# Expert bias rows for slim and narrow jobs: one row per quadrant by DMA, then a VectorE shuffle spreads it

A Trainium2 kernel in raw Bass, reviewed for correctness before it was run.

## The reference

~~~python
import math
import jax, jax.numpy as jnp
from jax import lax
import numpy as np
D_MODEL = 1024
BATCH = 1
SEQ = 1024
DEPTH = 1
HEAD_DIM = 64
CONV_WIDTH = D_MODEL // 2
CONV_K = 3
N_Q_HEADS = (D_MODEL // 2) // HEAD_DIM
N_KV_HEADS = 2
Q_PER_KV = N_Q_HEADS // N_KV_HEADS
ATTN_WIDTH = N_Q_HEADS * HEAD_DIM
KV_WIDTH = N_KV_HEADS * HEAD_DIM
MIX_WIDTH = CONV_WIDTH + ATTN_WIDTH
IN_WIDTH = 3 * CONV_WIDTH + ATTN_WIDTH + 2 * KV_WIDTH
WINDOW = 128
BLOCK = 128
N_BUCKETS = 32
MAX_DISTANCE = 128
N_EXPERTS = 32
TOP_K = 4
D_FF = D_MODEL
SWIGLU_LIMIT = 7.0
SWIGLU_ALPHA = 1.702
MOE_BLOCK = 128
EPS = 1e-5
kernel_name = "hymba_conv_swa_sink_t5_moe_block"
def rms_norm(x, g):
    xf = x.astype(jnp.float32)
    y = xf * lax.rsqrt(jnp.mean(xf * xf, axis=-1, keepdims=True) + EPS)
    return (y * g.astype(jnp.float32)).astype(x.dtype)
def t5_bucket(rel):
    n = jnp.maximum(rel, 0)
    max_exact = N_BUCKETS // 2
    nf = jnp.maximum(n, 1).astype(jnp.float32)
    large = max_exact + (jnp.log(nf / max_exact) / math.log(MAX_DISTANCE / max_exact)
                         * (N_BUCKETS - max_exact)).astype(jnp.int32)
    large = jnp.minimum(large, N_BUCKETS - 1)
    return jnp.where(n < max_exact, n, large)
def causal_short_conv(u, conv_w):
    S = u.shape[1]
    up = jnp.pad(u, ((0, 0), (CONV_K - 1, 0), (0, 0)))
    y = conv_w[CONV_K - 1] * up[:, CONV_K - 1:CONV_K - 1 + S]
    for j in range(CONV_K - 1):
        y = y + conv_w[j] * up[:, j:j + S]
    return y
def sliding_window_attention(q, k, v, sinks, rel_bias):
    B, S = q.shape[0], q.shape[1]
    nb = S // BLOCK
    qb = q.reshape(B, nb, BLOCK, N_KV_HEADS, Q_PER_KV, HEAD_DIM)
    def with_prev(t):
        tb = t.reshape(B, nb, BLOCK, N_KV_HEADS, HEAD_DIM)
        prev = jnp.pad(tb[:, :-1], ((0, 0), (1, 0), (0, 0), (0, 0), (0, 0)))
        return jnp.concatenate([prev, tb], axis=2)
    kw, vw = with_prev(k), with_prev(v)
    scores = jnp.einsum('bnqkgd,bnskd->bnkgqs', qb, kw,
                        preferred_element_type=jnp.float32) * (HEAD_DIM ** -0.5)
    qi = jnp.arange(BLOCK, dtype=jnp.int32)
    kj = jnp.arange(2 * BLOCK, dtype=jnp.int32)
    rel = qi[:, None] + BLOCK - kj[None, :]
    bias = rel_bias.astype(jnp.float32)[t5_bucket(rel)]
    bias = jnp.transpose(bias, (2, 0, 1)).reshape(N_KV_HEADS, Q_PER_KV, BLOCK, 2 * BLOCK)
    in_window = (rel >= 0) & (rel < WINDOW)
    key_pos = jnp.arange(nb, dtype=jnp.int32)[:, None] * BLOCK - BLOCK + kj[None, :]
    mask = in_window[None] & (key_pos >= 0)[:, None, :]
    logits = jnp.where(mask[None, :, None, None], scores + bias[None, None], -jnp.inf)
    sink = sinks.astype(jnp.float32).reshape(1, 1, N_KV_HEADS, Q_PER_KV, 1, 1)
    m = jnp.maximum(jnp.max(logits, axis=-1, keepdims=True), sink)
    p = jnp.exp(logits - m)
    denom = jnp.sum(p, axis=-1, keepdims=True) + jnp.exp(sink - m)
    out = jnp.einsum('bnkgqs,bnskd->bnqkgd', (p / denom).astype(v.dtype), vw)
    return out.reshape(B, S, ATTN_WIDTH)
def clamped_swiglu(hid):
    x_glu, x_lin = hid[..., ::2], hid[..., 1::2]
    x_glu = jnp.minimum(x_glu, SWIGLU_LIMIT)
    x_lin = jnp.clip(x_lin, -SWIGLU_LIMIT, SWIGLU_LIMIT)
    return x_glu * jax.nn.sigmoid(SWIGLU_ALPHA * x_glu) * (x_lin + 1.0)
def moe_ffn(h, w_router, b_router, w1, b1, w2, b2):
    T = h.shape[0]
    logits = jnp.matmul(h, w_router, preferred_element_type=jnp.float32) + b_router.astype(jnp.float32)
    top_vals, top_idx = lax.top_k(logits, TOP_K)
    gates = jax.nn.softmax(top_vals, axis=-1)
    e_flat = top_idx.reshape(-1).astype(jnp.int32)
    tok_flat = jnp.repeat(jnp.arange(T, dtype=jnp.int32), TOP_K)
    g_flat = gates.reshape(-1)
    order = jnp.argsort(e_flat, stable=True)
    e_s, tok_s, g_s = e_flat[order], tok_flat[order], g_flat[order]
    counts = jnp.bincount(e_flat, length=N_EXPERTS).astype(jnp.int32)
    starts = jnp.cumsum(counts) - counts
    padded = (counts + MOE_BLOCK - 1) // MOE_BLOCK * MOE_BLOCK
    pad_ends = jnp.cumsum(padded)
    pad_starts = pad_ends - padded
    dest = pad_starts[e_s] + (jnp.arange(T * TOP_K, dtype=jnp.int32) - starts[e_s])
    n_blocks = -(-(T * TOP_K + N_EXPERTS * MOE_BLOCK) // MOE_BLOCK)
    n_slots = n_blocks * MOE_BLOCK
    slot_tok = jnp.zeros((n_slots,), jnp.int32).at[dest].set(tok_s)
    slot_gate = jnp.zeros((n_slots,), jnp.float32).at[dest].set(g_s)
    block_start = jnp.arange(n_blocks, dtype=jnp.int32) * MOE_BLOCK
    block_expert = jnp.minimum(jnp.searchsorted(pad_ends, block_start, side='right'),
                               N_EXPERTS - 1).astype(jnp.int32)
    def expert_block(args):
        toks, gts, e = args
        xb = h[toks]
        hid = xb @ w1[e] + b1[e]
        yb = clamped_swiglu(hid) @ w2[e] + b2[e]
        return yb * gts[:, None].astype(yb.dtype)
    y_slots = lax.map(expert_block, (slot_tok.reshape(n_blocks, MOE_BLOCK),
                                     slot_gate.reshape(n_blocks, MOE_BLOCK), block_expert))
    y_slots = y_slots.reshape(n_slots, h.shape[-1])
    return jnp.zeros_like(h).at[slot_tok].add(y_slots.astype(h.dtype))
def setup_inputs(seed: int = 0) -> dict:
    key = jax.random.key(seed)
    ks = jax.random.split(key, 20)
    f32 = jnp.float32
    nrm = lambda k, shape, s: jax.random.normal(k, shape, f32) * s
    return {
        "x": nrm(ks[0], (BATCH, SEQ, D_MODEL), 1.0),
        "norm_mix": 1.0 + nrm(ks[1], (DEPTH, D_MODEL), 0.02),
        "w_in": nrm(ks[2], (DEPTH, D_MODEL, IN_WIDTH), D_MODEL ** -0.5),
        "b_in": nrm(ks[3], (DEPTH, IN_WIDTH), 0.02),
        "conv_w": nrm(ks[4], (DEPTH, CONV_K, CONV_WIDTH), CONV_K ** -0.5),
        "q_norm": 1.0 + nrm(ks[5], (DEPTH, HEAD_DIM), 0.02),
        "k_norm": 1.0 + nrm(ks[6], (DEPTH, HEAD_DIM), 0.02),
        "sinks": nrm(ks[7], (DEPTH, N_Q_HEADS), 1.0),
        "rel_bias": nrm(ks[8], (N_BUCKETS, N_Q_HEADS), 0.1),
        "out_norm_conv": 1.0 + nrm(ks[9], (DEPTH, CONV_WIDTH), 0.02),
        "out_norm_attn": 1.0 + nrm(ks[10], (DEPTH, ATTN_WIDTH), 0.02),
        "w_out": nrm(ks[11], (DEPTH, MIX_WIDTH, D_MODEL), MIX_WIDTH ** -0.5),
        "b_out": nrm(ks[12], (DEPTH, D_MODEL), 0.02),
        "norm_ffn": 1.0 + nrm(ks[13], (DEPTH, D_MODEL), 0.02),
        "w_router": nrm(ks[14], (DEPTH, D_MODEL, N_EXPERTS), D_MODEL ** -0.5),
        "b_router": nrm(ks[15], (DEPTH, N_EXPERTS), 0.01),
        "w1": nrm(ks[16], (DEPTH, N_EXPERTS, D_MODEL, 2 * D_FF), D_MODEL ** -0.5),
        "b1": nrm(ks[17], (DEPTH, N_EXPERTS, 2 * D_FF), 0.02),
        "w2": nrm(ks[18], (DEPTH, N_EXPERTS, D_FF, D_MODEL), D_FF ** -0.5),
        "b2": nrm(ks[19], (DEPTH, N_EXPERTS, D_MODEL), 0.02),
    }
def reference(x, norm_mix, w_in, b_in, conv_w, q_norm, k_norm, sinks, rel_bias,
              out_norm_conv, out_norm_attn, w_out, b_out, norm_ffn,
              w_router, b_router, w1, b1, w2, b2):
    B, S, D = x.shape
    cuts = [CONV_WIDTH, 2 * CONV_WIDTH, 3 * CONV_WIDTH, 3 * CONV_WIDTH + ATTN_WIDTH,
            3 * CONV_WIDTH + ATTN_WIDTH + KV_WIDTH]
    for l in range(DEPTH):
        h = rms_norm(x, norm_mix[l])
        proj = h @ w_in[l] + b_in[l]
        b_gate, c_gate, u, q, k, v = jnp.split(proj, cuts, axis=-1)
        y_conv = b_gate * causal_short_conv(c_gate * u, conv_w[l])
        q = rms_norm(q.reshape(B, S, N_Q_HEADS, HEAD_DIM), q_norm[l])
        k = rms_norm(k.reshape(B, S, N_KV_HEADS, HEAD_DIM), k_norm[l])
        v = v.reshape(B, S, N_KV_HEADS, HEAD_DIM)
        y_attn = sliding_window_attention(q, k, v, sinks[l], rel_bias)
        mix = jnp.concatenate([rms_norm(y_conv, out_norm_conv[l]),
                               rms_norm(y_attn, out_norm_attn[l])], axis=-1)
        x = x + mix @ w_out[l] + b_out[l]
        h2 = rms_norm(x, norm_ffn[l]).reshape(B * S, D)
        x = x + moe_ffn(h2, w_router[l], b_router[l], w1[l], b1[l], w2[l], b2[l]).reshape(B, S, D)
    return x
_drawn_inputs = setup_inputs
def setup_inputs(seed=0):
    import zlib
    import numpy as np
    out = dict(_drawn_inputs(seed))
    spreads = {}
    factors = {'sinks': 5.325, 'b1': 6.852, 'b2': 7.921}
    for name, (base, spread) in spreads.items():
        noise = np.random.default_rng([zlib.crc32(name.encode()), seed]).standard_normal(out[name].shape)
        drawn = base * np.exp(spread * noise) if base else spread * noise
        out[name] = __import__('jax').numpy.asarray(drawn.astype(out[name].dtype))
    for name, factor in factors.items():
        out[name] = (out[name] * factor).astype(out[name].dtype)
    return out
~~~

## The kernel before

This version passed the check below.

Parts that the change does not touch are left out, as marked.

~~~python
from contextlib import ExitStack
import numpy as np
import concourse.bass as bass
from concourse import mybir
ALU = mybir.AluOpType
ACT = mybir.ActivationFunctionType
F32 = mybir.dt.float32
BF16 = mybir.dt.bfloat16
I32 = mybir.dt.int32
U32 = mybir.dt.uint32
AX_X = mybir.AxisListType.X
P = 128
D = 1024
S = 1024
NB = S // P
KD = D // P
CW = 512
CC = CW // P
HD = 64
NH = 8
HALF = NH // 2
NKV = 2
AW = NH * HD
KVW = NKV * HD
QKV0 = 3 * CW
IN_W = 3 * CW + AW + 2 * KVW
NBUCKET = 32
MAX_DISTANCE = 128
NE = 32
TOP_K = 4
LIMIT = 7.0
ALPHA = 1.702
EPS = 1e-5
MASKED = -1e30
CAP = 256
SIZE_STEP = 8
SIZES = tuple(range(P, 209, SIZE_STEP)) + (CAP,)
TILE = 32
TILES = 3
SLIM = TILES * TILE
PIECES = 12
P1 = 8
LOADS = PIECES // 2
PW = 256
LW = 2 * PW
W1_LOADS = P1 // 2
Q = 32
RING = 6
REL_W = 384
C_ID, C_TRI, C_IOTA, C_ONES, C_E, C_PART, C_TOK, C_HOT = 0, 128, 256, 512, 640, 672, 673, 721
C_STACK = 689
C_MASK = C_HOT + REL_W
C_W = C_MASK + REL_W
def constants():
    c = np.zeros((P, C_W), np.float32)
    p = np.arange(P)
    c[:, C_ID:C_ID + P] = np.eye(P)
    c[:, C_TRI:C_TRI + P] = p[:, None] < p[None, :]
# ... lines 59 to 74 left out
class Event:
    def __init__(self, sem, unit=1, credit=0):
        self.sem, self.unit, self.credit = sem, unit, credit
    def of(self, t):
        n = t + (1 + self.credit)
        return n if self.unit == 1 else n * self.unit
class Rounds:
    def __init__(self, sem, per, credit=0):
# ... lines 83 to 99 left out
def mixer(nc, x_rows, out_rows, h2_rows, rel_rows, norm_mix, w_in, b_in, conv_w, q_norm, k_norm, sinks,
# ... lines 101 to 103 left out
    with ExitStack() as ctx:
        def sb(name, shape, dt=F32):
            return ctx.enter_context(nc.sbuf_tensor(name, shape, dt))
        def ps(name, shape):
            return ctx.enter_context(nc.psum_tensor(name, shape, F32))
        all_sems = []
        def sem(name):
            all_sems.append(ctx.enter_context(nc.semaphore(name)))
# ... lines 112 to 313 left out
        def _(sp):
# ... lines 315 to 317 left out
            for dst, src in early:
                sp.dma_start(dst, src).then_inc(early_loaded, 16)
            def load_conv_w(pair):
                for j in range(3):
                    part = slice(j * CW + 2 * pair * P, j * CW + 2 * (pair + 1) * P)
                    sp.dma_start(w_in_sb[:, :, part], w_rows[:, :, part]).then_inc(conv_w_loaded[pair], 16)
            for i in range(2):
                part = slice(i * KD // 2, (i + 1) * KD // 2)
                sp.dma_start(w_in_sb[:, part, QKV0:IN_W], w_rows[:, part, QKV0:IN_W]).then_inc(qkv_w_loaded[i], 16)
            sp.dma_start(b_qkv_row[:], b_in[0, QKV0:IN_W].partition_broadcast(P)).then_inc(qkv_b_loaded, 16)
            sp.dma_start(sink_row[:], sinks[0].partition_broadcast(P)).then_inc(sink_loaded, 16)
            load_conv_w(0)
            wait(sp, x_normed, 0)
# ... lines 331 to 337 left out
            for dst, src in late:
                sp.dma_start(dst, src).then_inc(late_loaded, 16)
            def load_block(n, rows):
                wait(sp, x_normed, n)
                sp.dma_start(x_in[:], rows).then_inc(x_loaded.sem, 16)
            def load_residual(t):
                wait(sp, x1_ready, t - 1)
                sp.dma_start(x_res[:], x_rows[bass.ds(t * P, P), :]).then_inc(res_loaded.sem, 16)
            with sp.Fori(1, NB - 1) as t:
                load_residual(t - 1)
# ... lines 348 to 351 left out
        def _(pool):
            for e in credited:
                pool.sem_inc(e.sem, e.unit * e.credit)
            nc.gpsimd.memset(minus_half[:], -0.5).then_inc(cleared, 1)
            nc.gpsimd.memset(before[:, 0, :], 0.0).then_inc(cleared, 1)
            nc.gpsimd.memset(v_keys[:], 0.0).then_inc(cleared, 1)
            nc.gpsimd.memset(kT[:], 0.0).then_inc(cleared, 1)
            nc.gpsimd.memset(conv_x[:], 0.0).then_inc(cleared, 1)
            pool.wait_ge(cleared, 5)
            def rsqrt(mean, t, src, dst, done):
                wait(pool, mean, t)
                nc.gpsimd.tensor_tensor(dst, src, minus_half[:, 0:src.shape[1]], ALU.pow).then_inc(done.sem, 1)
            rsqrt(x_mean, 0, ms_x, rstd_x, x_rstd)
            rsqrt(qk_mean, 0, ms_qk, rstd_qk, qk_rstd)
            pool.wait_ge(cst_loaded, 16)
            pool.wait_ge(vectors_ready, 1)
            pool.wait_ge(bias_loaded, 16)
            ones_row = cst[:, C_ONES:C_ONES + P].unsqueeze(1).broadcast_to([P, NH, P])
            nc.gpsimd.tensor_tensor(bias_prev[:], bias_all[:, :, 0:P], ones_row, ALU.mult).then_inc(bias_saved, 1)
# ... lines 371 to 415 left out
        def _(act):
# ... lines 417 to 419 left out
            def norm_x(n):
                wait(act, x_rstd, n)
                nc.scalar.activation(xn[:], x_in[:], ACT.Copy, scale=rstd_x).then_inc(x_normed.sem, 1)
            def scale_hT(n):
                wait(act, hT_raw, n - 1)
# ... lines 425 to 447 left out
            for dst, src in rows:
                act.dma_start(dst, src).then_inc(rows_loaded, 16)
            square_x(0)
            norm_x(0)
            act.wait_ge(rel_made, 1)
            act.dma_start(rel_rows, rel_row).then_inc(rel_stored, 16)
            act.wait_ge(vectors_ready, 1)
            nc.scalar.activation(q_scale_col[:], q_norm_col, ACT.Copy, scale=HD ** -0.5).then_inc(scale_made, 1)
            act.wait_ge(rel_stored, 16)
            act.wait_ge(cleared, 5)
            slanted = bass.AP(tensor=rel_rows.tensor, offset=0, ap=[[1, P], [REL_W, NH], [1, 2 * P]])
            act.dma_start(bias_all[:], slanted).then_inc(bias_loaded, 16)
            square_qk(0)
            act.wait_ge(scale_made, 1)
            act.wait_ge(cleared, 5)
            def one_block(t, more):
                if more:
# ... lines 465 to 471 left out
                nc.scalar.activation(qT[:, :, ::-1], ps_s[:, 0:512].rearrange("p (h q) -> p h q", h=NH // 2),
                                     ACT.Copy, scale=q_scale_col[:]).then_inc(qT_ready.sem, 1)
                add_u_bias(t, 1)
                if more:
# ... lines 476 to 492 left out
                nc.scalar.activation(h2[:], x1[:], ACT.Square, accum_out=ss_f).then_inc(x1_squared.sem, 1)
                act.dma_start(out_rows[bass.ds(t * P, P), :], x1[:]).then_inc(stored.sem, 16)
                wait(act, h2_ready, t)
                act.dma_start(h2_rows[bass.ds(t * P, P), :], h2[:]).then_inc(stored.sem, 16)
                for i in range(0 if more else 2):
                    wait(act, h2_turned[i], 0)
# ... lines 499 to 512 left out
        def _(dve):
# ... lines 514 to 615 left out
            def read_turned(t, i):
                wait(dve, p_turned[i], t)
                for j in range(2):
                    nc.vector.tensor_tensor(pT[:, i, j, :].rearrange("p (h q) -> p h q", h=HALF),
                                            ps_turned[i].rearrange("p (h q) -> p h q", h=HALF),
                                            keys_in[:, j, :].unsqueeze(1).broadcast_to([P, HALF, P]),
                                            ALU.mult).then_inc(pT_ready[i][j].sem, 1)
            dve.wait_ge(cleared, 5)
            x_to_mean(0)
            dve.wait_ge(early_loaded, all_early)
# ... lines 626 to 656 left out
            def one_block(t, more, first=False):
# ... lines 658 to 740 left out
                then_wait(t, nc.vector.tensor_tensor(
                    hot[:], cst[:, C_E:C_E + NE].unsqueeze(1).broadcast_to([P, TOP_K, NE]),
                    best_f[:, 0:TOP_K].unsqueeze(2).broadcast_to([P, TOP_K, NE]), ALU.is_equal))
                then_wait(t, nc.vector.tensor_reduce(picked[:, bass.ds(t, 1), :].rearrange("p o e -> p (o e)"),
                                                     hot[:].rearrange("p k e -> p e k"), AX_X, ALU.max))
                nc.vector.tensor_tensor(before[:, bass.ds(t + 1, 1), :].rearrange("p o e -> p (o e)"),
# ... lines 747 to 761 left out
        def _(pe):
# ... lines 763 to 826 left out
            zeros = conv_x[:].rearrange("p c q -> p (c q)")
            pe.wait_ge(cleared, 5)
            hold_clock(3, zeros)
            pe.wait_ge(cst_loaded, 16)
# ... lines 831 to 843 left out
            def one_block(t, more):
# ... lines 845 to 905 left out
                last.then_inc(routed.sem, 1)
            with pe.Fori(0, NB - 1) as t:
                one_block(t, True)
            one_block(NB - 1, False)
            hold_clock(3, cst)
def experts(nc, h2_rows, out_rows, w1, b1, w2, b2, cst, tri_b, ones_b, picked, gates, before, token, limits, marks):
# ... lines 912 to 915 left out
    BITS, DIGITS = 6, 4
    WORDS = len(SIZES) // DIGITS
    COLUMNS = len(SIZES) + 1
# ... lines 919 to 921 left out
    with ExitStack() as ctx:
        def sb(name, shape, dt=F32):
            return ctx.enter_context(nc.sbuf_tensor(name, shape, dt))
        def ps(name, shape):
            return ctx.enter_context(nc.psum_tensor(name, shape, F32))
        def sem(name):
            return ctx.enter_context(nc.semaphore(name))
# ... lines 929 to 934 left out
        def wait(eng, e, t):
            eng.wait_ge(e.sem, e.of(t))
        w_slot = sb("w_slot", [P, LOADS, KD, 2 * PW])
        b1T = sb("b1T", [P, 2 * P1, NE])
        b2T = sb("b2T", [P, KD, NE])
        b1_cur = sb("b1_cur", [P, 2 * P1])
        b2_cur = sb("b2_cur", [P, KD])
        b1_row = sb("b1_row", [P, 2 * D])
        b2_row = sb("b2_row", [P, D])
        hid = sb("hid", [P, 2, LW])
        place = sb("place", [P, NB, NE])
        gate_parts = sb("gate_parts", [P, NB, 3, NE], BF16)
        base_row = sb("base_row", [P, P])
        job_row = sb("job_row", [1, 2 * P], I32)
        jobs = sb("jobs", [1, 3], I32)
        iota_b = sb("iota_b", [P, CAP], BF16)
        place_cur = sb("place_cur", [P, NB])
        match = sb("match", [P, NB, CAP], BF16)
        entry = sb("entry", [P, NB, 5], BF16)
# ... lines 954 to 1029 left out
        cur_ready = event("cur_ready")
        b2_ready = event("b2_ready")
        glu_ready = [event(f"glu_ready{p}") for p in range(P1)]
        sig_ready = [event(f"sig_ready{p}") for p in range(P1)]
        scaled = [event(f"scaled{p}") for p in range(P1)]
        act_ready = [event(f"act_ready{p}") for p in range(P1)]
        y_turned = event("y_turned")
        y_gated = event("y_gated")
        w_used = [unit_done[2 * i + 1] for i in range(LOADS)]
        b1_loaded = event("b1_loaded", 16)
        b2_loaded = event("b2_loaded", 16)
        hid_biased = [event(f"hid_biased{c}") for c in range(W1_LOADS)]
        b2_gated = event("b2_gated")
        last_turned = event("last_chunk_turned")
        hid_read = [event(f"hid_read{c}", 1, 1) for c in range(W1_LOADS)]
        out_read = [event(f"out_read{m}", 1, 1) for m in range(2)]
        min_ready = [event(f"min_ready{c}") for c in range(W1_LOADS)]
        sigmoid_ready = [event(f"sigmoid_ready{c}") for c in range(W1_LOADS)]
        gated_ready = [event(f"gated_ready{c}") for c in range(W1_LOADS)]
        rows_ready = [event(f"rows_ready{c}") for c in range(W1_LOADS)]
        actT_ready = [event(f"actT_ready{c}") for c in range(W1_LOADS)]
        def rounds(name, per, credit=0):
            e = Rounds(sem(name), per, credit)
            if credit:
                credited_rounds.append(e)
            return e
        credited_rounds = []
        b1_spread = event("b1_spread", 64)
        b2_spread = event("b2_spread", 16)
        round_done = rounds("round_done", TILES - 1)
        round_read = rounds("round_read", TILES - 1, 1)
        slim_min = rounds("slim_min_ready", TILES)
        slim_clip = rounds("slim_clip_ready", TILES)
        slim_sig = rounds("slim_sigmoid_ready", TILES)
        slim_gated = rounds("slim_gated", TILES)
        slim_rows = rounds("slim_rows_ready", TILES)
        slim_turned = rounds("slim_rows_turned", TILES)
        slim_actT = rounds("slim_actT_ready", TILES)
# ... lines 1068 to 1073 left out
        TABLES = 6
        block = ctx.enter_context(nc.Block())
        def job_loop(eng):
            eng.wait_ge(experts_read, 1)
            eng.wait_ge(table_ready, TABLES)
            n = eng.value_load(jobs[0:1, 0:1], min_val=1, max_val=most_jobs)
            return eng.Fori(0, n)
        def job_counts(eng):
            eng.wait_ge(experts_read, 1)
            eng.wait_ge(table_ready, TABLES)
            wide = eng.value_load(ends[0:1, last_size - 1:last_size], min_val=0, max_val=most_jobs)
            slim_jobs = eng.value_load(jobs[0:1, 2:3], min_val=0, max_val=most_jobs)
            narrow_jobs = eng.value_load(jobs[0:1, 1:2], min_val=0, max_val=most_jobs)
            full = eng.value_load(ends[0:1, len(SIZES):COLUMNS], min_val=0, max_val=most_jobs)
            return wide, slim_jobs, narrow_jobs, full
        def wait_round(eng, e, jobs_done, t):
            eng.wait_ge(e.sem, e.of(jobs_done * e.per, t))
# ... lines 1091 to 1095 left out
        def expert_of(eng, q):
            return eng.value_load(job_row[0:1, bass.ds(q, 1)], min_val=0, max_val=NE - 1)
        def size_at(q):
            return job_row[0:1, bass.ds(q + P, 1)]
        def size_of(eng, q):
            return eng.value_load(size_at(q), min_val=0, max_val=last_size)
        @block.sync
        def _(sp):
            def load_pieces(i, e):
                w, first = (w1, 2 * i * PW) if 2 * i < P1 else (w2, (2 * i - P1) * PW)
                src = w[0, e, :, first:first + 2 * PW].rearrange("o (k p) f -> p (o k) f", p=P)
                sp.dma_start(w_slot[:, i, :, :], src).then_inc(w_loaded[i].sem, 16)
            sp.wait_ge(pool_moved.sem, 32)
            sp.wait_ge(rows_moved.sem, 16)
            wide, slim_jobs, narrow_jobs, full = job_counts(sp)
            with sp.If(wide > 0):
                with sp.Fori(0, wide) as q:
                    e = expert_of(sp, q)
                    for i in range(LOADS):
                        wait(sp, w_used[i], q - 1)
                        load_pieces(i, bass.ds(e, 1))
            with sp.If(slim_jobs > 0):
                with sp.Fori(0, slim_jobs) as s:
                    q = s + wide
                    e = expert_of(sp, q)
                    for i in range(W1_LOADS):
                        wait(sp, w_used[i], q - 1)
                        src = w1[0, bass.ds(e, 1), 2 * i * P:2 * (i + 1) * P, :].rearrange("o (k p) f -> p (o k) f", p=P)
                        sp.dma_start(w_slot[:, i, :, :].rearrange("p (k c) f -> p k (c f)", k=2), src).then_inc(w_loaded[i].sem, 16)
                    wait(sp, hid_read[W1_LOADS - 1], s - 1)
                    for g in range(W1_LOADS):
                        src = b1[0, bass.ds(e, 1), g * LW:(g + 1) * LW].rearrange("o f -> (o f)")
                        sp.dma_start(b1_row[g * TILE:(g + 1) * TILE, 0:LW], src.partition_broadcast(TILE)).then_inc(b1_spread.sem, 16)
                    for i in range(2):
                        wait(sp, w_used[W1_LOADS + i], q - 1)
                        src = w2[0, bass.ds(e, 1), 4 * i * P:4 * (i + 1) * P, :].rearrange("o (k p) f -> p (o k) f", p=P)
                        sp.dma_start(w_slot[:, W1_LOADS + i, :, :].rearrange("p (k c) f -> p k (c f)", k=4),
                                     src).then_inc(w_loaded[W1_LOADS + i].sem, 16)
                    wait(sp, out_read[1], s - 1)
                    src = b2[0, bass.ds(e, 1), :].rearrange("o f -> (o f)")
                    sp.dma_start(b2_row[0:SLIM, :], src.partition_broadcast(SLIM)).then_inc(b2_spread.sem, 16)
            with sp.If(narrow_jobs > 0):
                def load_narrow(t, first_bias_behind):
                    q = t + full
                    e = expert_of(sp, q)
                    for i in range(LOADS):
                        wait(sp, w_used[i], q - 1)
                        load_pieces(i, bass.ds(e, 1))
                        if i == first_bias_behind:
                            wait(sp, hid_read[W1_LOADS - 1], t + slim_jobs - 1)
                            src = b1[0, bass.ds(e, 1), :].rearrange("o f -> (o f)")
                            sp.dma_start(b1_row[:], src.partition_broadcast(P)).then_inc(b1_loaded.sem, 16)
                    wait(sp, out_read[1], t + slim_jobs - 1)
                    src = b2[0, bass.ds(e, 1), :].rearrange("o f -> (o f)")
                    sp.dma_start(b2_row[:], src.partition_broadcast(P)).then_inc(b2_loaded.sem, 16)
                load_narrow(0, 0)
                with sp.If(narrow_jobs > 1):
                    with sp.Fori(1, narrow_jobs) as t:
                        load_narrow(t, W1_LOADS - 1)
        @block.gpsimd
        def _(pool):
            pool.dma_start(y_rows[0:NE, 0, :], b1[0, :, 0:D]).then_inc(pool_moved.sem, 16)
            pool.dma_start(y_rows[0:NE, 1, :], b1[0, :, D:2 * D]).then_inc(rows_moved.sem, 16)
            pool.dma_start(b2_rows[0:NE, :], b2[0]).then_inc(pool_moved.sem, 16)
            for e in credited:
                pool.sem_inc(e.sem, e.unit * e.credit)
            for e in credited_rounds:
                pool.sem_inc(e.sem, e.credit)
# ... lines 1164 to 1168 left out
            def second_block(size, move):
                (small, a), (middle, b), (_, c) = second_rows
                with pool.If(size > small):
                    with pool.If(size > middle):
                        move(c)
                    with pool.Else():
# ... lines 1175 to 1185 left out
            def gather(t):
                get(gathered_a, 0, P)
                second_block(size_of(pool, t), lambda n: get(gathered_b, 1, n))
            def scatter(t):
                def put(i, n):
# ... lines 1191 to 1210 left out
            with pool.If(slim_jobs > 0):
                with pool.Fori(0, slim_jobs) as s:
# ... lines 1213 to 1217 left out
                    wait(pool, rows_moved, s - 1)
                    wait(pool, out_read[1], s)
                    carry_wait(q, 1)
                    nc.gpsimd.indirect_dma_start(
                        out=out_rows, out_offset=bass.IndirectOffsetOnAxis(ap=idx_cur[0:SLIM, 0:1], axis=0),
                        in_=y_rows[0:SLIM, 0, :], in_offset=None, compute_op=ALU.add).then_inc(rows_moved.sem, 16)
            with pool.If(narrow_jobs > 0):
                with pool.Fori(0, narrow_jobs) as t:
                    q = t + full
                    wait(pool, xT_ready, q)
# ... lines 1228 to 1230 left out
                    wait(pool, rows_moved, t + slim_jobs - 1)
                    wait(pool, out_read[1], t + slim_jobs)
                    carry_wait(q, 1)
                    nc.gpsimd.indirect_dma_start(
# ... lines 1235 to 1237 left out
            wait(pool, pool_moved, wide - 1)
            wait(pool, rows_moved, narrow_jobs + slim_jobs - 1)
        @block.scalar
        def _(act):
# ... lines 1242 to 1247 left out
            for bank in ps_flat:
                nc.scalar.activation(bank, cst[:, 0:2 * CAP], ACT.Copy, scale=0.0).then_inc(units_cleared, 1)
            act.wait_ge(parts_left[1], 1)
            nc.scalar.copy(gate_parts[:, :, 2, :], gates[:]).then_inc(parts_cast[2], 1)
            act.wait_ge(biases_turned, 1)
            turned = ps_flat[0].rearrange("p (j u e) -> p j u e", u=2, e=NE)
            b1_units = b1T[:].rearrange("p (j u) e -> p j u e", u=2)
            nc.scalar.copy(b1_units[:, :, 0, :], turned[:, :, 0, :]).then_inc(biases_read, 1)
            nc.scalar.activation(b1_units[:, :, 1, :], turned[:, :, 1, :], ACT.Identity,
                                 bias=cst[:, C_ONES:C_ONES + 1]).then_inc(biases_read, 1)
            nc.scalar.copy(b2T[:], ps_flat[1][:, 0:KD * NE].rearrange(
                "p (m e) -> p m e", e=NE)).then_inc(biases_read, 1)
            act.wait_ge(biases_read, 3)
            for i in (0, 2):
                wait(act, x_turned[i], 0)
                nc.scalar.copy(xT[:, 2 * i:2 * i + 2, :], ps_x[i][:]).then_inc(xT_read, 1)
            def wide_job(q):
                e = expert_of(act, q)
                wait(act, unit_read[PIECES - 1], q - 1)
                nc.scalar.copy(b2_cur[:], b2T[:, :, bass.ds(e, 1)].rearrange("p m o -> p (m o)")).then_inc(b2_ready.sem, 1)
                for p in range(P1):
                    wait(act, glu_ready[p], q)
                    nc.scalar.activation(sig[:, p % 3, :], glu[:, p % 3, :], ACT.Sigmoid,
                                         scale=ALPHA).then_inc(sig_ready[p].sem, 1)
                wait(act, b2_ready, q)
                for p in range(P1, PIECES):
# ... lines 1274 to 1280 left out
                for h in range(2):
                    last = nc.scalar.activation(y_rows[:, h, :], y_rows[:, h, :], ACT.Copy, scale=gate_cur[:, h:h + 1])
                last.then_inc(y_gated.sem, 1)
            def narrow_job(t, q):
                for c in range(W1_LOADS):
                    wait(act, min_ready[c], t)
                    nc.scalar.activation(sig[:, c % 2, :], glu[:, c % 2, :], ACT.Sigmoid,
                                         scale=ALPHA).then_inc(sigmoid_ready[c].sem, 1)
                wait(act, last_turned, t)
                nc.scalar.copy(act_T[:, KD - 2:KD, 0:P], ps_act[:, 0:2, :]).then_inc(actT_ready[W1_LOADS - 1].sem, 1)
                wait(act, b2_loaded, t)
                wait(act, cur_ready, q)
                nc.scalar.activation(b2_row[:], b2_row[:], ACT.Copy, scale=gate_cur[:, 0:1]).then_inc(b2_gated.sem, 1)
            wide, slim_jobs, narrow_jobs, full = job_counts(act)
            with act.If(wide > 0):
                with act.Fori(0, wide) as q:
                    wide_job(q)
            def slim_sigmoid(s, t):
                wait_round(act, slim_min, s, t)
                nc.scalar.activation(sig[:, t, :], glu[:, t, :], ACT.Sigmoid, scale=ALPHA).then_inc(slim_sig.sem, 1)
            def slim_read_act(s, t):
                wait_round(act, slim_turned, s, t)
                nc.scalar.copy(act_T[:].rearrange("p (g r) n -> p r g n", r=2)[:, :, :, t * TILE:(t + 1) * TILE],
                               ps_act[:, 0:2, :].rearrange("p r (g n) -> p r g n", g=W1_LOADS)).then_inc(slim_actT.sem, 1)
            def slim_read_out(s, q, t):
                if t < TILES - 1:
                    wait_round(act, slim_out, s, t)
                else:
                    wait(act, w_used[LOADS - 1], q)
                for g in range(W1_LOADS):
                    last = nc.scalar.copy(y_rows[t * TILE:(t + 1) * TILE, 0, g * PW:(g + 1) * PW],
                                          ps_flat[TILES + t][g * TILE:(g + 1) * TILE, 0:PW])
                last.then_inc(slim_out_read.sem, 1)
            with act.If(slim_jobs > 0):
                with act.Fori(0, slim_jobs) as s:
                    q = s + wide
                    slim_sigmoid(s, 0)
                    slim_sigmoid(s, 1)
                    slim_read_act(s, 0)
                    slim_sigmoid(s, 2)
                    slim_read_act(s, 1)
                    slim_read_act(s, 2)
                    wait(act, b2_spread, s)
                    wait(act, cur_ready, q)
                    nc.scalar.activation(b2_row[0:SLIM, :], b2_row[0:SLIM, :], ACT.Copy,
                                         scale=gate_cur[0:SLIM, 0:1]).then_inc(slim_b2.sem, 1)
                    slim_read_out(s, q, 0)
                    slim_read_out(s, q, 1)
                    slim_read_out(s, q, 2)
            with act.If(narrow_jobs > 0):
                with act.Fori(0, narrow_jobs) as t:
                    narrow_job(t, t + full)
        @block.vector
        def _(dve):
# ... lines 1335 to 1376 left out
            then_wait(v.scalar_tensor_tensor(out=limits[:, 1, :], in0=limits[:, 0, :], scalar=first[:],
                                             in1=held[:].broadcast_to([P, last_size]), op0=ALU.add, op1=ALU.is_lt,
                                             accum_out=size[:]))
            then_wait(v.scalar_tensor_tensor(out=slim[:], in0=first[:], scalar=float(SLIM), in1=held[:], op0=ALU.add,
                                             op1=ALU.is_ge))
            then_wait(v.scalar_tensor_tensor(out=past[:], in0=slim[:], scalar=-float(P // 2), in1=past[:], op0=ALU.mult,
# ... lines 1383 to 1451 left out
            def wide_job(q, squares):
                e = expert_of(dve, q)
                e_next = expert_of(dve, q + 2)
                v.tensor_copy(b1_cur[:], b1T[:, :, bass.ds(e, 1)].rearrange("p m o -> p (m o)")).then_inc(b1_ready.sem, 1)
                wait(dve, b1_ready, q)
                for p in range(P1):
# ... lines 1458 to 1472 left out
                turn_x(q + 1, squares)
                match_tokens(q + 2, bass.ds(e_next, 1), base_row[:, bass.ds(q + 2, 1)])
                turn_y(q, squares)
            def match_narrow(t, e, base):
# ... lines 1477 to 1481 left out
                    last = v.tensor_scalar(match[:, b, 0:P], iota_b[:, 0:P], place_cur[:, b:b + 1], None, ALU.is_equal)
                last.then_inc(matched.sem, 1)
            def read_narrow_list(t):
                wait(dve, listed, t)
                v.tensor_copy(list_sb[:, 0, :], ps_list[:, 0:5]).then_inc(list_read.sem, 1)
                wait(dve, list_read, t)
                v.scalar_tensor_tensor(out=idx_next[:, 0:1], in0=list_sb[:, 0, 0:1], scalar=32.0, in1=list_sb[:, 0, 1:2],
                                       op0=ALU.mult, op1=ALU.add).then_inc(idx_ready.sem, 1)
                v.tensor_reduce(gate_next[:, 0:1], list_sb[:, 0, 2:5], AX_X, ALU.add).then_inc(gate_summed.sem, 1)
            def clip_rows(t, q, c):
                if c == 0:
                    wait(dve, b1_loaded, t)
                wait(dve, w_used[c], q)
                v.tensor_tensor(hid[:, c % 2, :], ps_hid[c], b1_row[:, c * LW:(c + 1) * LW],
                                ALU.add).then_inc(hid_read[c].sem, 1)
                wait(dve, hid_read[c], t if c < W1_LOADS - 1 else t + slim_jobs)
                pairs = hid[:, c % 2, :].rearrange("p (f u) -> p f u", u=2)
                v.tensor_scalar(glu[:, c % 2, :], pairs[:, :, 0], LIMIT, None, ALU.min).then_inc(min_ready[c].sem, 1)
                v.tensor_scalar(lin[:, c % 2, :], pairs[:, :, 1], LIMIT, -LIMIT, ALU.min,
                                ALU.max).then_inc(hid_biased[c].sem, 1)
            def finish_rows(t, c):
# ... lines 1503 to 1515 left out
            def narrow_job(t, q):
# ... lines 1517 to 1533 left out
                for m in range(2):
                    cols = slice(m * LW, (m + 1) * LW)
                    wait(dve, w_used[W1_LOADS + m], q)
                    v.scalar_tensor_tensor(out=y_rows[:, 0, cols], in0=ps_out[m], scalar=gate_cur[:, 0:1],
                                           in1=b2_row[:, cols], op0=ALU.mult, op1=ALU.add).then_inc(out_read[m].sem, 1)
                match_narrow(q + 2, bass.ds(e_next, 1), base_row[:, bass.ds(q + 2, 1)])
            wide, slim_jobs, narrow_jobs, full = job_counts(dve)
            most_wide = dve.value_load(ends[0:1, last_size - 1 - small:last_size - small], min_val=0, max_val=most_jobs)
            with dve.If(most_wide > 0):
                with dve.Fori(0, most_wide) as q:
                    wide_job(q, CAP // Q)
            with dve.If(most_wide < wide):
                with dve.Fori(most_wide, wide) as q:
                    wide_job(q, P // Q + 1)
            def slim_clip_round(s, q, t):
                if t == 0:
                    wait(dve, b1_spread, s)
                if t < TILES - 1:
                    wait_round(dve, round_done, s, t)
                else:
                    wait(dve, w_used[W1_LOADS - 1], q)
                last = v.tensor_tensor(hid[:, t % 2, :], ps_flat[t], b1_row[:, 0:LW], ALU.add)
                if t < TILES - 1:
                    last.then_inc(round_read.sem, 1)
                    wait_round(dve, round_read, s, t)
                else:
                    last.then_inc(hid_read[W1_LOADS - 1].sem, 1)
                    wait(dve, hid_read[W1_LOADS - 1], s)
                pairs = hid[:, t % 2, :].rearrange("p (f u) -> p f u", u=2)
                v.tensor_scalar(glu[:, t, :], pairs[:, :, 0], LIMIT, None, ALU.min).then_inc(slim_min.sem, 1)
                v.tensor_scalar(lin[:, t, :], pairs[:, :, 1], LIMIT, -LIMIT, ALU.min, ALU.max).then_inc(slim_clip.sem, 1)
            def slim_finish_round(s, t):
# ... lines 1566 to 1571 left out
                v.scalar_tensor_tensor(out=act_rows[:, t % 2 * PW:(t % 2 + 1) * PW], in0=lin[:, t, :], scalar=1.0,
                                       in1=sig[:, t, :], op0=ALU.add, op1=ALU.mult).then_inc(slim_rows.sem, 1)
            with dve.If(slim_jobs > 0):
                with dve.Fori(0, slim_jobs) as s:
                    q = s + wide
                    e_next = expert_of(dve, q + 2)
# ... lines 1578 to 1594 left out
                    v.scalar_tensor_tensor(out=y_rows[0:SLIM, 0, :], in0=y_rows[0:SLIM, 0, :], scalar=gate_cur[0:SLIM, 0:1],
                                           in1=b2_row[0:SLIM, :], op0=ALU.mult, op1=ALU.add).then_inc(out_read[1].sem, 1)
            with dve.If(narrow_jobs > 0):
                with dve.Fori(0, narrow_jobs) as t:
                    narrow_job(t, t + full)
        @block.tensor
        def _(pe):
# ... lines 1602 to 1614 left out
            def piece(q, p, n):
# ... lines 1616 to 1619 left out
                first = p % 2 * PW
                wait(pe, unit_read[(p + RING) % PIECES], q - 1 if p < RING else q)
                for u in range(2):
                    for k in range(KD):
# ... lines 1624 to 1642 left out
            def first_layer(t, q, c):
# ... lines 1644 to 1649 left out
                elif c < TILES:
                    wait(pe, hid_read[W1_LOADS - 1], slim_jobs - 1)
                else:
                    wait_round(pe, slim_out_read, slim_jobs - 1, c - TILES)
                wait(pe, hid_read[c], t - 1 if c < W1_LOADS - 1 else t + slim_jobs - 1)
                for k in range(KD):
                    last = pe.matmul(ps_hid[c], xT[:, k, 0:P], w_slot[:, c, k, :], start=(k == 0), stop=(k == KD - 1))
                last.then_inc(w_used[c].sem, 1)
            def second_layer(t, q, m, ks):
                for k in ks:
                    if k == 0:
                        wait(pe, w_loaded[W1_LOADS + m], q)
                        wait(pe, unit_read[RING + W1_LOADS + m], wide - 1)
                        wait_round(pe, slim_out_read, slim_jobs - 1, W1_LOADS + m - TILES)
                        wait(pe, out_read[m], t - 1 if m == 0 else t + slim_jobs - 1)
                    if m == 0 and k % 2 == 0:
                        wait(pe, actT_ready[k // 2], t)
# ... lines 1667 to 1799 left out
            def slim_job(s, q):
                wait(pe, xT_ready, q)
                for k in range(KD - 2):
                    if k % 2 == 0:
                        wait(pe, w_loaded[k // 2], q)
                    for t in range(TILES):
                        if k == 0:
# ... lines 1807 to 1809 left out
                            else:
                                wait(pe, hid_read[W1_LOADS - 1], s - 1)
                        last = slim_first(t, k)
                    if k % 2 == 1:
# ... lines 1814 to 1817 left out
                for t in range(TILES):
# ... lines 1819 to 1821 left out
                    last = slim_first(t, KD - 1)
                    last.then_inc(round_done.sem if t < TILES - 1 else w_used[W1_LOADS - 1].sem, 1)
                slim_second(s, q, 0, range(0, 4))
                slim_turn(s, 1)
# ... lines 1826 to 1842 left out
def program(nc, x, norm_mix, w_in, b_in, conv_w, q_norm, k_norm, sinks, rel_bias, out_norm_conv,
# ... lines 1844 to 1846 left out
    h2_rows = nc.dram_tensor("h2_rows", (S, D), F32, kind="Internal").ap()
    rel_rows = nc.dram_tensor("rel_rows", (NH, REL_W), F32, kind="Internal").ap()
    with ExitStack() as ctx:
        cst = ctx.enter_context(nc.sbuf_tensor("cst", [P, C_HOT], F32))
        tri_b = ctx.enter_context(nc.sbuf_tensor("tri_b", [P, P], BF16))
        ones_b = ctx.enter_context(nc.sbuf_tensor("ones_b", [P, P], BF16))
        picked = ctx.enter_context(nc.sbuf_tensor("picked", [P, NB, NE], BF16))
        gates = ctx.enter_context(nc.sbuf_tensor("gates", [P, NB, NE], F32))
        before = ctx.enter_context(nc.sbuf_tensor("before", [P, NB + 1, NE], BF16))
        token = ctx.enter_context(nc.sbuf_tensor("token", [P, NB], F32))
        limits = ctx.enter_context(nc.sbuf_tensor("limits", [P, 2, len(SIZES) - 1], F32))
        marks = ctx.enter_context(nc.sbuf_tensor("marks", [P, len(SIZES) + 1], F32))
# ... lines 1859 to 1862 left out
_INS = ["x", "norm_mix", "w_in", "b_in", "conv_w", "q_norm", "k_norm", "sinks", "rel_bias", "out_norm_conv",
        "out_norm_attn", "w_out", "b_out", "norm_ffn", "w_router", "b_router", "w1", "b1", "w2", "b2"]
def kernel(**inputs):
# ... lines 1866 to 1871 left out
    for name in _INS:
        a = _np.ascontiguousarray(inputs[name])
        arrays[f"in_{name}_dram"] = a
        args.append(nc.dram_tensor(f"in_{name}_dram", a.shape, _mybir.dt.from_np(a.dtype), kind="ExternalInput").ap())
    const = constants()
    arrays["const_dram"] = const
    args.append(nc.dram_tensor("const_dram", const.shape, F32, kind="ExternalInput").ap())
    args.append(nc.dram_tensor("out_dram", (1, S, D), F32, kind="ExternalOutput").ap())
# ... lines 1880 to 1883 left out
~~~

## The change

The slim and narrow expert jobs need their bias rows repeated over the partitions, and until now the DMA queue wrote every copy. This version loads one row per 32-partition quadrant into the staging tiles `b1_in` and `b2_in`. VectorE then spreads each row over its quadrant with `stream_shuffle`. The staging tiles are freed as soon as they have been spread, so the next job's biases can be fetched early, ahead of its weights. Four bias semaphores become a load event, a spread event and a one-time clear.

~~~diff
--- before.py
+++ after.py
@@ -45,8 +45,9 @@
 LW = 2 * PW
 W1_LOADS = P1 // 2
 Q = 32
 RING = 6
+BIAS_LOADS = 5
 REL_W = 384
 C_ID, C_TRI, C_IOTA, C_ONES, C_E, C_PART, C_TOK, C_HOT = 0, 128, 256, 512, 640, 672, 673, 721
 C_STACK = 689
 C_MASK = C_HOT + REL_W
@@ -940,8 +941,10 @@
         b1_cur = sb("b1_cur", [P, 2 * P1])
         b2_cur = sb("b2_cur", [P, KD])
         b1_row = sb("b1_row", [P, 2 * D])
         b2_row = sb("b2_row", [P, D])
+        b1_in = sb("b1_in", [P, 2 * D])
+        b2_in = sb("b2_in", [P, D])
         hid = sb("hid", [P, 2, LW])
         place = sb("place", [P, NB, NE])
         gate_parts = sb("gate_parts", [P, NB, 3, NE], BF16)
         base_row = sb("base_row", [P, P])
@@ -1035,10 +1038,11 @@
         act_ready = [event(f"act_ready{p}") for p in range(P1)]
         y_turned = event("y_turned")
         y_gated = event("y_gated")
         w_used = [unit_done[2 * i + 1] for i in range(LOADS)]
-        b1_loaded = event("b1_loaded", 16)
-        b2_loaded = event("b2_loaded", 16)
+        bias_loaded = event("expert_biases_loaded", 16 * BIAS_LOADS)
+        bias_spread = event("expert_biases_spread", 1, 1)
+        bias_cleared = sem("expert_biases_cleared")
         hid_biased = [event(f"hid_biased{c}") for c in range(W1_LOADS)]
         b2_gated = event("b2_gated")
         last_turned = event("last_chunk_turned")
         hid_read = [event(f"hid_read{c}", 1, 1) for c in range(W1_LOADS)]
@@ -1053,10 +1057,8 @@
             if credit:
                 credited_rounds.append(e)
             return e
         credited_rounds = []
-        b1_spread = event("b1_spread", 64)
-        b2_spread = event("b2_spread", 16)
         round_done = rounds("round_done", TILES - 1)
         round_read = rounds("round_read", TILES - 1, 1)
         slim_min = rounds("slim_min_ready", TILES)
         slim_clip = rounds("slim_clip_ready", TILES)
@@ -1104,8 +1106,14 @@
             def load_pieces(i, e):
                 w, first = (w1, 2 * i * PW) if 2 * i < P1 else (w2, (2 * i - P1) * PW)
                 src = w[0, e, :, first:first + 2 * PW].rearrange("o (k p) f -> p (o k) f", p=P)
                 sp.dma_start(w_slot[:, i, :, :], src).then_inc(w_loaded[i].sem, 16)
+            def load_biases(j, e, first_bias, n):
+                wait(sp, bias_spread, j - 1)
+                for g in range(P // Q):
+                    sp.dma_start(b1_in[g * Q:g * Q + 1, 0:n], first_bias(g)).then_inc(bias_loaded.sem, 16)
+                src = b2[0, bass.ds(e, 1), :].rearrange("o f -> (o f)").partition_broadcast(P // Q)
+                sp.dma_start(b2_in[0:P:Q, :], src).then_inc(bias_loaded.sem, 16)
             sp.wait_ge(pool_moved.sem, 32)
             sp.wait_ge(rows_moved.sem, 16)
             wide, slim_jobs, narrow_jobs, full = job_counts(sp)
             with sp.If(wide > 0):
@@ -1113,46 +1121,31 @@
                     e = expert_of(sp, q)
                     for i in range(LOADS):
                         wait(sp, w_used[i], q - 1)
                         load_pieces(i, bass.ds(e, 1))
+            sp.wait_ge(bias_cleared, 6)
             with sp.If(slim_jobs > 0):
                 with sp.Fori(0, slim_jobs) as s:
                     q = s + wide
                     e = expert_of(sp, q)
+                    load_biases(s, e, lambda g: b1[0, bass.ds(e, 1), g * LW:(g + 1) * LW], LW)
                     for i in range(W1_LOADS):
                         wait(sp, w_used[i], q - 1)
                         src = w1[0, bass.ds(e, 1), 2 * i * P:2 * (i + 1) * P, :].rearrange("o (k p) f -> p (o k) f", p=P)
                         sp.dma_start(w_slot[:, i, :, :].rearrange("p (k c) f -> p k (c f)", k=2), src).then_inc(w_loaded[i].sem, 16)
-                    wait(sp, hid_read[W1_LOADS - 1], s - 1)
-                    for g in range(W1_LOADS):
-                        src = b1[0, bass.ds(e, 1), g * LW:(g + 1) * LW].rearrange("o f -> (o f)")
-                        sp.dma_start(b1_row[g * TILE:(g + 1) * TILE, 0:LW], src.partition_broadcast(TILE)).then_inc(b1_spread.sem, 16)
                     for i in range(2):
                         wait(sp, w_used[W1_LOADS + i], q - 1)
                         src = w2[0, bass.ds(e, 1), 4 * i * P:4 * (i + 1) * P, :].rearrange("o (k p) f -> p (o k) f", p=P)
                         sp.dma_start(w_slot[:, W1_LOADS + i, :, :].rearrange("p (k c) f -> p k (c f)", k=4),
                                      src).then_inc(w_loaded[W1_LOADS + i].sem, 16)
-                    wait(sp, out_read[1], s - 1)
-                    src = b2[0, bass.ds(e, 1), :].rearrange("o f -> (o f)")
-                    sp.dma_start(b2_row[0:SLIM, :], src.partition_broadcast(SLIM)).then_inc(b2_spread.sem, 16)
             with sp.If(narrow_jobs > 0):
-                def load_narrow(t, first_bias_behind):
+                with sp.Fori(0, narrow_jobs) as t:
                     q = t + full
                     e = expert_of(sp, q)
+                    load_biases(t + slim_jobs, e, lambda g: b1[0, bass.ds(e, 1), :], 2 * D)
                     for i in range(LOADS):
                         wait(sp, w_used[i], q - 1)
                         load_pieces(i, bass.ds(e, 1))
-                        if i == first_bias_behind:
-                            wait(sp, hid_read[W1_LOADS - 1], t + slim_jobs - 1)
-                            src = b1[0, bass.ds(e, 1), :].rearrange("o f -> (o f)")
-                            sp.dma_start(b1_row[:], src.partition_broadcast(P)).then_inc(b1_loaded.sem, 16)
-                    wait(sp, out_read[1], t + slim_jobs - 1)
-                    src = b2[0, bass.ds(e, 1), :].rearrange("o f -> (o f)")
-                    sp.dma_start(b2_row[:], src.partition_broadcast(P)).then_inc(b2_loaded.sem, 16)
-                load_narrow(0, 0)
-                with sp.If(narrow_jobs > 1):
-                    with sp.Fori(1, narrow_jobs) as t:
-                        load_narrow(t, W1_LOADS - 1)
         @block.gpsimd
         def _(pool):
             pool.dma_start(y_rows[0:NE, 0, :], b1[0, :, 0:D]).then_inc(pool_moved.sem, 16)
             pool.dma_start(y_rows[0:NE, 1, :], b1[0, :, D:2 * D]).then_inc(rows_moved.sem, 16)
@@ -1257,8 +1250,11 @@
                                  bias=cst[:, C_ONES:C_ONES + 1]).then_inc(biases_read, 1)
             nc.scalar.copy(b2T[:], ps_flat[1][:, 0:KD * NE].rearrange(
                 "p (m e) -> p m e", e=NE)).then_inc(biases_read, 1)
             act.wait_ge(biases_read, 3)
+            for i in range(6):
+                cleared = b1_in[:, i * 512:(i + 1) * 512] if i < 4 else b2_in[:, (i - 4) * 512:(i - 3) * 512]
+                nc.scalar.activation(cleared, cst[:, 0:512], ACT.Copy, scale=0.0).then_inc(bias_cleared, 1)
             for i in (0, 2):
                 wait(act, x_turned[i], 0)
                 nc.scalar.copy(xT[:, 2 * i:2 * i + 2, :], ps_x[i][:]).then_inc(xT_read, 1)
             def wide_job(q):
@@ -1287,9 +1283,9 @@
                     nc.scalar.activation(sig[:, c % 2, :], glu[:, c % 2, :], ACT.Sigmoid,
                                          scale=ALPHA).then_inc(sigmoid_ready[c].sem, 1)
                 wait(act, last_turned, t)
                 nc.scalar.copy(act_T[:, KD - 2:KD, 0:P], ps_act[:, 0:2, :]).then_inc(actT_ready[W1_LOADS - 1].sem, 1)
-                wait(act, b2_loaded, t)
+                wait(act, bias_spread, t + slim_jobs)
                 wait(act, cur_ready, q)
                 nc.scalar.activation(b2_row[:], b2_row[:], ACT.Copy, scale=gate_cur[:, 0:1]).then_inc(b2_gated.sem, 1)
             wide, slim_jobs, narrow_jobs, full = job_counts(act)
             with act.If(wide > 0):
@@ -1319,9 +1315,9 @@
                     slim_read_act(s, 0)
                     slim_sigmoid(s, 2)
                     slim_read_act(s, 1)
                     slim_read_act(s, 2)
-                    wait(act, b2_spread, s)
+                    wait(act, bias_spread, s)
                     wait(act, cur_ready, q)
                     nc.scalar.activation(b2_row[0:SLIM, :], b2_row[0:SLIM, :], ACT.Copy,
                                          scale=gate_cur[0:SLIM, 0:1]).then_inc(slim_b2.sem, 1)
                     slim_read_out(s, q, 0)
@@ -1487,11 +1483,16 @@
                 wait(dve, list_read, t)
                 v.scalar_tensor_tensor(out=idx_next[:, 0:1], in0=list_sb[:, 0, 0:1], scalar=32.0, in1=list_sb[:, 0, 1:2],
                                        op0=ALU.mult, op1=ALU.add).then_inc(idx_ready.sem, 1)
                 v.tensor_reduce(gate_next[:, 0:1], list_sb[:, 0, 2:5], AX_X, ALU.add).then_inc(gate_summed.sem, 1)
+            def spread_biases(j, n):
+                wait(dve, bias_loaded, j)
+                v.stream_shuffle(b1_row[:, 0:n], b1_in[:, 0:n], [0] * Q)
+                v.stream_shuffle(b2_row[:], b2_in[:], [0] * Q).then_inc(bias_spread.sem, 1)
+                wait(dve, bias_spread, j)
             def clip_rows(t, q, c):
                 if c == 0:
-                    wait(dve, b1_loaded, t)
+                    spread_biases(t + slim_jobs, 2 * D)
                 wait(dve, w_used[c], q)
                 v.tensor_tensor(hid[:, c % 2, :], ps_hid[c], b1_row[:, c * LW:(c + 1) * LW],
                                 ALU.add).then_inc(hid_read[c].sem, 1)
                 wait(dve, hid_read[c], t if c < W1_LOADS - 1 else t + slim_jobs)
@@ -1546,9 +1547,9 @@
                 with dve.Fori(most_wide, wide) as q:
                     wide_job(q, P // Q + 1)
             def slim_clip_round(s, q, t):
                 if t == 0:
-                    wait(dve, b1_spread, s)
+                    spread_biases(s, LW)
                 if t < TILES - 1:
                     wait_round(dve, round_done, s, t)
                 else:
                     wait(dve, w_used[W1_LOADS - 1], q)
~~~

## The check

The check is the build for the chip, then a run in the instruction-level simulator with its race detector on. The run must end, and the outputs must be finite and agree with the reference within bounds. The ways it can end:

A. it passes
B. a data race: two accesses to the same memory (SBUF, PSUM or DRAM) that nothing orders, a PSUM bank conflict among them
C. a semaphore race: a wait that different increments can meet, or an increment or clear that is not ordered with a wait and can change what the wait sees
D. deadlock or hang: instructions wait on each other for ever, whether the build finds the cycle, the simulator stops, or the run times out
E. NaN or inf turns up in an output or on the way
F. wrong values: finite, but they differ from the reference by more than the check allows
G. a read of memory that was never written or still holds another tile's data, or an access out of bounds
H. the build refuses the kernel: no space, an operand or instruction that the hardware rules do not allow, or a check of the builder such as low-precision accumulation
I. the chip stops the program with an error

## The review, before the run

**Staging tiles `b1_in`, `b2_in`.** ACT clears them and SP's DMAs refill four rows per job. DVE reads all 128 partitions.
- The clear covers everything. Four 512-column pieces make 2048 and two make 1024, with six increments against `sp.wait_ge(bias_cleared, 6)`. The shuffle therefore meets no unwritten bytes.
- DVE is ordered after the clear through SP: ACT, `bias_cleared`, SP, DMA, `bias_loaded`, DVE.
- Refill waits on `wait(sp, bias_spread, j - 1)`. Only the second shuffle increments, but one engine completes in order. The kernel already relies on this with `last.then_inc(matched.sem, 1)`.

**Counts.** `bias_loaded` has unit 16 × 5 = 80. Four `b1` DMAs and one `b2` DMA give 80 per job. Job j+1's DMAs cannot start before job j's spread, which follows its wait for 80(j+1), so no later DMA can fill an earlier count.

`bias_spread` has credit 1.
- SP at j = 0 waits for 1, which the credit meets.
- After job j the value is j+2, which is what DVE and ACT wait for.
- Slim uses j = s and narrow uses j = t + `slim_jobs`, alike on SP, DVE and ACT, so the sequence has no gap. Wide jobs touch neither event.

**Deadlock.** SP blocks at job j until DVE spreads job j-1. By then all of job j-1's loads have been issued. `spread_biases` runs before the wait on that job's first-layer result. Reaching it needs the finish of job j-2, whose loads are older. The clear depends only on ACT's setup. No cycle was found.

**`b1_row`.** DVE is now its writer and stays its reader. Each read is followed by a wait on `hid_read` or `round_read`, so the next spread finds it drained. The spread's own read-after-write has `wait(dve, bias_spread, j)`. The Trainium skill, "VectorE: DVE Perf Modes", says such a same-engine read needs a semaphore.

**`b2_row`.** DVE spreads, ACT scales in place after `wait(act, bias_spread, ...)`, and DVE reads it in the final `scalar_tensor_tensor`. ACT's wait also places it after the previous job's DVE read.

The removed SP wait on `out_read[1]` leaves one pair with less explicit order. This is the slim job's last `scalar_tensor_tensor` reading `b2_row`, against the next job's shuffle writing it. Unless an omitted line waits, only DVE's program order separates them. It is a write after a read on one in-order engine, so the earlier stream is ahead of the later one. In narrow jobs `match_narrow` follows that read. Its per-partition `place_cur` operand should force a DVE wait that drains the read. The slim pair deserves the least trust.

**Shapes and values.** Slim puts `b1[e, g*512:(g+1)*512]` on partition 32g, and the mask `[0] * Q` copies it over partitions 32g to 32g+31. This is the old layout, since `TILE` and `Q` are both 32. Narrow puts the full 2048-wide row on all four. `b2` is the same row everywhere. These are copies, so the numerics do not change.

**Strided DMA.** `b2_in[0:P:Q, :]` steps 32 partitions in dim 0, with a four-row broadcast source. The Trainium skill, "DMA: Bandwidth & Descriptors", faults later dims that step partitions, because the partition comes from dim 0. Here the step is in dim 0 and the destination rows are distinct. The one-row rule for compute operands does not cover this DMA, and the shuffles use plain unit-step tiles.

**Space.** The two tiles add 12 KiB per partition. `w_slot` takes 96 KiB. The visible tiles with plausible sizes for the omitted ones come to about 190 KiB, so about 200 KiB against the roughly 208 KiB usable in the Trainium skill, "SBUF — State Buffer". It is tight but probably fits.

**Names.** Each removed event had one visible waiter, and each was replaced. The number of semaphores falls by one. The new local `cleared` in the ACT block would clash only with an earlier use of an outer name there, and none is visible.

Chances: A 0.70, B 0.12, C 0.02, D 0.02, E 0.01, F 0.03, G 0.02, H 0.07, I 0.01.

Forecast: A

## The result

The version failed with a data race.

~~~text
RaceCondition: Single-core race (core 0)
WRITE(b2_row) without proper synchronization with prior op READ(b2_row) which is DVE instruction #2644, but this WRITE is only synchronized with DVE instructions through #2634.
Prior Instruction I-2994 : DVE TensorScalarPtr wait:S[slim_out_read]>=R[DVE_tmp_2991] out=[dt.float32@y_rows_set:[[2048, 96], [1, 1024]]] in=[dt.float32@y_rows_set:[[2048, 96], [1, 1024]], dt.float32@gate_cur_set:[[2, 96], [1, 1]], dt.float32@b2_row_set:[[1024, 96], [1, 1024]]] op0=AluOpType.mult reverse0=False op1=AluOpType.add reverse1=False apply_transpose=False is_tensor_scalar_addr=False is_scalar_tensor_tensor=True is_tensor_tensor_scan=False negate_second_output=False  update:S[out_read1]++1
Current Instruction I-3031 : DVE StreamShuffle out=[dt.float32@b2_row_set:[[1024, 128], [1, 1024]]] in=[dt.float32@b2_in_set:[[1024, 128], [1, 1024]]] mask=(0, 0, 0, 0, 0, 0, 0, 0, 0, 0, 0, 0, 0, 0, 0, 0, 0, 0, 0, 0, 0, 0, 0, 0, 0, 0, 0, 0, 0, 0, 0, 0)  update:S[expert_biases_spread]++1
~~~

## The repair

A later version passed the same check. Against the failing version:

~~~diff
--- before.py
+++ after.py
@@ -938,18 +938,19 @@
         w_slot = sb("w_slot", [P, LOADS, KD, 2 * PW])
         b1T = sb("b1T", [P, 2 * P1, NE])
         b2T = sb("b2T", [P, KD, NE])
         b1_cur = sb("b1_cur", [P, 2 * P1])
         b2_cur = sb("b2_cur", [P, KD])
         b1_row = sb("b1_row", [P, 2 * D])
         b2_row = sb("b2_row", [P, D])
         b1_in = sb("b1_in", [P, 2 * D])
         b2_in = sb("b2_in", [P, D])
+        bias_seen = sb("bias_seen", [P, 1])
         hid = sb("hid", [P, 2, LW])
         place = sb("place", [P, NB, NE])
         gate_parts = sb("gate_parts", [P, NB, 3, NE], BF16)
         base_row = sb("base_row", [P, P])
         job_row = sb("job_row", [1, 2 * P], I32)
         jobs = sb("jobs", [1, 3], I32)
         iota_b = sb("iota_b", [P, CAP], BF16)
         place_cur = sb("place_cur", [P, NB])
         match = sb("match", [P, NB, CAP], BF16)
@@ -1480,18 +1481,20 @@
             def read_narrow_list(t):
                 wait(dve, listed, t)
                 v.tensor_copy(list_sb[:, 0, :], ps_list[:, 0:5]).then_inc(list_read.sem, 1)
                 wait(dve, list_read, t)
                 v.scalar_tensor_tensor(out=idx_next[:, 0:1], in0=list_sb[:, 0, 0:1], scalar=32.0, in1=list_sb[:, 0, 1:2],
                                        op0=ALU.mult, op1=ALU.add).then_inc(idx_ready.sem, 1)
                 v.tensor_reduce(gate_next[:, 0:1], list_sb[:, 0, 2:5], AX_X, ALU.add).then_inc(gate_summed.sem, 1)
             def spread_biases(j, n):
                 wait(dve, bias_loaded, j)
+                wait(dve, out_read[1], j - 1)
+                v.tensor_copy(bias_seen[:], b2_in[:, 0:1])
                 v.stream_shuffle(b1_row[:, 0:n], b1_in[:, 0:n], [0] * Q)
                 v.stream_shuffle(b2_row[:], b2_in[:], [0] * Q).then_inc(bias_spread.sem, 1)
                 wait(dve, bias_spread, j)
             def clip_rows(t, q, c):
                 if c == 0:
                     spread_biases(t + slim_jobs, 2 * D)
                 wait(dve, w_used[c], q)
                 v.tensor_tensor(hid[:, c % 2, :], ps_hid[c], b1_row[:, c * LW:(c + 1) * LW],
                                 ALU.add).then_inc(hid_read[c].sem, 1)
~~~

## Which parts matter

Each of these was run through the same check:

- only the part of the repair at lines 947 to 947 (from `hid = sb("hid", [P, 2, LW])`) of the failing version: failed with a data race, as before

## Why

The pair is named by the tool. The read is the last instruction of the slim loop body. It writes `y_rows[0:SLIM, 0, :]`, takes `in1=b2_row[0:SLIM, :]` and ends with `.then_inc(out_read[1].sem, 1)`. The message shows the same operands, 96 partitions and `update:S[out_read1]++1`. The write is `v.stream_shuffle(b2_row[:], b2_in[:], [0] * Q)` in `spread_biases`, with `update:S[expert_biases_spread]++1`.

Before the change, SP filled `b2_row` by DMA behind a wait on `out_read[1]`: `s - 1` for slim jobs, `t + slim_jobs - 1` for narrow ones. That wait ordered the new biases after the previous job's read. The change removed both waits and moved the write to DVE. `out_read[1]` still counts the read, but no printed DVE line waits on it before the shuffle. PE and Pool do wait on it; the printed PE wait is in `second_layer`, and no printed wait carries the previous job's count from there to the shuffle.

The wait that `spread_biases` does have cannot stand in for it:
- `wait(dve, bias_loaded, j)` needs 80(j+1).
- Job j's DMAs are issued after `wait(sp, bias_spread, j - 1)`, which is met by job j-1's second shuffle.
- Job j-1's read of `b2_row` comes later in that job. The load event therefore vouches for DVE only up to job j-1's shuffle.

Other waits in the code bring DVE's known progress up to #2634. The read is #2644, ten instructions beyond it. The checker does not take program order between two DVE compute instructions as ordering a write after a read. Nor did an instruction in between help: the `b1_row` shuffle, with no wait on it, already stands just before the flagged one.

Which job boundary was flagged is an inference. The slim job's own shuffle comes earlier in the body than I-2994. If numbers follow build order, as `DVE_tmp_2991` beside I-2994 suggests, I-3031 is the narrow job's shuffle. The pair is then the last slim job against the first narrow one. Whether the boundaries between two slim jobs or two narrow jobs are also open is not settled, because omitted lines may wait there.

In the repair, the line that answers the message is `wait(dve, out_read[1], j - 1)`. The event has credit 1 and `of(t)` is t + 2. For j = 0 it asks for 1, which the credit supplies. After j jobs the count is j + 1, which is what `of(j - 1)` asks. It waits for the completion of the very read named, for every boundary, since slim and narrow jobs share the event. It adds no cycle: the increment comes from an earlier DVE instruction. This is a real ordering, so it is a cure under the checker's rule.

`bias_seen` and `v.tensor_copy(bias_seen[:], b2_in[:, 0:1])` do not touch `b2_row`, and no printed line reads `bias_seen`. The declaration alone was run and failed as before. The copy cannot order the read by anything in the printed code. What it is for is not settled, and neither the wait without the copy nor the copy without the wait was run.

## On a chip

Probably no harm on a chip, though no run shows it: the earlier instruction has to stream its inputs before a whole `b1_row` shuffle and then the `b2_row` shuffle run on the same queue. The Trainium skill, "VectorE: DVE Perf Modes", measures stale data for a read after a write with no semaphore, and says that one intervening DVE op removed it; it reports no measurement of a write in one instruction after a read in an earlier one. This rests on that page and on the order of the code.

## The review in hindsight

The review found the right two instructions and still forecast A, giving B 0.12. The step that went wrong is "It is a write after a read on one in-order engine, so the earlier stream is ahead of the later one." That argues about the datapath, while the check is a race detector that wants a semaphore. Whether it accepts program order within an engine was assumed.

The review had used the stricter standard two paragraphs earlier. It cleared `b1_row` because "Each read is followed by a wait on `hid_read` or `round_read`". Applied to `b2_row`, that standard gives no printed DVE wait on `out_read[1]`. The diff showed the loss directly: both `wait(sp, out_read[1], ...)` lines were deleted and `spread_biases` gained no counterpart.

It considered the slim job's read only "against the next job's shuffle", and checked the narrow case only for a narrow reader. The step from the last slim job to the first narrow one, to which the instruction numbers point, was not followed separately. The omitted lines could have held a wait, and the review said so. Even so, a deleted wait with no visible replacement deserved more than 0.12.

## What to carry to other kernels

When a buffer's writer moves from a DMA queue to an engine that also reads it, list every wait the old writer made and find each one again in front of the new write. This race detector wants a wait or an explicit drain for a write after a read even between two compute instructions of one engine, and an instruction in between with no wait on it did not count here. A load event orders other engines' earlier work only as far as the loader's own waits reach: if the loader is released early in a job, the event says nothing of reads later in that job. Check the boundaries between different loops that share the buffer as well as successive trips of one loop.
